# A change to a kernel

A Trainium2 kernel in raw Bass. Each change is traced through the code before it is run; then its result is given, and at the end why.

## The inputs

From the reference program:

~~~python
D_MODEL = 1024
BATCH = 1
SEQ = 256
DEPTH = 4
DEC_BATCH = 8
DEC_SEQ = 1
PAST_LEN = 256
PAGE_SIZE = 128
N_MIXERS = 3
N_LAYERS_A = (DEPTH + 2) // 3
N_LAYERS_B = (DEPTH + 1) // 3
N_LAYERS_C = DEPTH // 3
EPS = 1e-6
A_CHUNK = 128
A_HALF = 3 * D_MODEL
A_GROUPS = 8
A_GROUP_DIM = A_HALF // A_GROUPS
GLA_HEADS = 4
GLA_DK = D_MODEL // 2 // GLA_HEADS
GLA_DV = D_MODEL // GLA_HEADS
GLA_GATE_RANK = 16
GLA_GATE_NORM = 16.0
GLA_CHUNK = 64
GLA_PROJ = 2 * GLA_HEADS * GLA_DK + 2 * GLA_HEADS * GLA_DV + GLA_GATE_RANK
MOBA_HEADS = 16
MOBA_DH = D_MODEL // MOBA_HEADS
MOBA_BLOCK = 256
MOBA_TOPK = 3
MOBA_QBLK = 8
REL_BUCKETS = 32
REL_MAX_DIST = 128
D_FF = -(-8 * D_MODEL // (3 * 256)) * 256
kernel_name = "interleaved_sgu_gla_moba_decoder_step"
~~~

The reference program's inputs, by name, type and shape:

~~~text
x_prompt: float32 [1, 256, 1024]
x_sample: float32 [8, 1, 1024]
cache_k: float32 [1, 20, 128, 16, 64]
cache_v: float32 [1, 20, 128, 16, 64]
page_table: int32 [8, 2]
state_gla: float32 [1, 8, 4, 128, 256]
norm_mix: float32 [4, 1024]
norm_ffn: float32 [4, 1024]
norm_final: float32 [1024]
w_in_a: float32 [2, 1024, 6144]
ln_a_g: float32 [2, 3072]
ln_a_b: float32 [2, 3072]
w_s_a: float32 [2, 8, 128, 128]
b_s_a: float32 [2, 8, 128]
w_out_a: float32 [2, 3072, 1024]
w_in_b: float32 [1, 1024, 3088]
w_gate_b: float32 [1, 16, 512]
b_gate_b: float32 [1, 512]
gn_b: float32 [1, 256]
w_out_b: float32 [1, 1024, 1024]
w_in_c: float32 [1, 1024, 3072]
w_out_c: float32 [1, 1024, 1024]
rel_bias: float32 [32, 16]
w_up: float32 [4, 1024, 5632]
w_down: float32 [4, 2816, 1024]
~~~

## The kernel

This version passes the check below. Parts that the changes do not touch are left out, as marked.

~~~python
from contextlib import ExitStack
import concourse.bass as bass
from concourse import mybir
import numpy as np
F32 = mybir.dt.float32
F32R = mybir.dt.float32r
I32 = mybir.dt.int32
ALU = mybir.AluOpType
ACT = mybir.ActivationFunctionType
AX = mybir.AxisListType
P = 128
D = 1024
DC = D // P
SEQ = 256
NSAMP = 8
TOK = SEQ + NSAMP
NBLK = SEQ // P
DEPTH = 4
EPS = 1e-6
HALF = 3 * D
# ... lines 21 to 29 left out
NPAGES = 2
NPOOL = NSAMP * NPAGES * 5 // 4
BUCKETS = 32
MAXDIST = 128
STRIP = 3 * P - 1
NEG = -1e30
DFF = 2816
FC = DFF // P
KC = 8
PW = 256
SLOTS = 2
# ... lines 41 to 47 stand in the diff
def run_loop(eng, start, end, body, peel=False):
    if peel:
        body(start, True)
        start += 1
    if end - start == 1:
        body(start, False)
    elif start < end:
        with eng.Fori(start, end) as i:
            body(i, False)
# ... lines 57 to 60 left out
def chunk(tensor, m):
    return tensor[:, one(m), :].rearrange("p a t -> p (a t)")
class Steps:
    def __init__(self, sem, names):
        self.sem, self.names, self.at = sem, names, 0
# ... lines 66 to 73 left out
def make_plan():
    now = dict(piece=0, tile=0, norm=0, func=0, turn=0, act=0)
    phases = {}
    def add(name, **count):
# ... lines 78 to 80 left out
    add("load", tile=DC, norm=1)
    for layer in range(DEPTH):
        if layer % 3 == 0:
            add(("in", layer), piece=2 * HC // 2, tile=2 * HC, func=2 * HC, turn=HC)
            add(("mix", layer), act=HC)
            add(("out", layer), piece=4 * HC // KC, tile=DC, norm=1)
        else:
            turns = 2 * DC // 2 if layer % 3 == 1 else 3 * DC
            add(("in", layer), piece=3 * DC // 2, tile=3 * DC, func=turns, turn=turns)
            add(("mix", layer), act=DC)
            add(("out", layer), piece=DC // 2, tile=DC, norm=1)
        add(("up", layer), piece=FC, tile=2 * FC, func=FC, act=FC)
        add(("down", layer), piece=12, tile=DC, norm=int(layer < DEPTH - 1))
    add("final", tile=DC)
    return phases
def build(nc, A):
    ph = make_plan()
    with ExitStack() as ctx:
        def sem(name):
            return ctx.enter_context(nc.semaphore(name))
        allps = ctx.enter_context(nc.psum_tensor("banks", [P, 8, 512], F32))
        ps = [allps[:, b, :] for b in range(8)]
        SS = ps[4]
        TURN = [ps[5], ps[6]]
        start_of, top = {}, [16640]
        def sb(name, shape, dt=F32):
            size = int(np.prod(shape[1:])) * 4
            start_of[name] = top[0]
            top[0] += -(-size // 32) * 32
            return nc.alloc_sbuf_tensor_at(name, shape, dt, offset=start_of[name])
        def over(name, host, offset, shape, dt=F32):
            start_of[name] = start_of[host] + offset
            return nc.alloc_sbuf_tensor_at(name, shape, dt, offset=start_of[host] + offset)
        raw = sb("raw", [P, SLOTS, KC, PW])
        whi = sb("whi", [P, SLOTS, KC, PW], F32R)
        wlo = sb("wlo", [P, SLOTS, KC, PW], F32R)
        x = sb("x", [P, DC, TOK])
        xh = sb("xh", [P, DC, TOK], F32R)
        xl = sb("xl", [P, DC, TOK], F32R)
        xg = sb("xg", [P, 2, TOK])
        tbuf = sb("tbuf", [P, BANKS, TOK])
        gbuf = sb("gbuf", [P, BANKS, TOK])
        gs = sb("gs", [P, 2, TOK])
        abuf = sb("abuf", [P, 2, TOK])
# ... lines 125 to 131 stand in the diff
        own = sb("own", [P, NSAMP])
        head_of = sb("head_of", [P, MH])
        cols = sb("cols", [P, 70])
        w_rank = sb("w_rank", [P, DC, RANK])
        w_gate = sb("w_gate", [RANK, GH * DK])
        table = sb("table", [1, NSAMP * NPAGES], I32)
        lncols = sb("lncols", [P, 4 * HC])
        stats = sb("stats", [P, NBLK, 6, 6])
        moments = sb("moments", [P, NBLK, 2])
        lnstd = sb("lnstd", [P, NBLK])
        lninv = sb("lninv", [P, NBLK])
        lnshift = sb("lnshift", [P, NBLK])
        small = sb("small", [P, 16])
        eps = sb("eps", [P, 1])
        softs = sb("softs", [P, 2, 3, NBLK, 2])
        acth = sb("acth", [P, HC, TOK], F32R)
        actl = sb("actl", [P, HC, TOK], F32R)
        feat = sb("feat", [P, HC, TOK])
        vt = sb("vt", [P, NBLK, HALF])
        vts = sb("vts", [NSAMP, HALF])
        assert top[0] <= 229344, top[0]
        TAIL = DC * TOK * 4
        xin = over("xin", "vt", 0, [P, NBLK + 1, D])
        col_rows = over("col_rows", "vt", 4 * 3 * D, [70, P])
        ln_rows = over("ln_rows", "vt", 4 * 3 * D + 512, [4 * HC, P])
        ytok = over("ytok", "vt", 0, [P, NBLK + 1, D])
        yout = over("yout", "acth", 0, [P, NBLK + 1, D])
        gain_fin = over("gain_fin", "feat", 0, [P, D])
        x_sq = over("x_sq", "feat", 0, [P, DC, TOK])
        ws_nat = over("ws_nat", "acth", 0, [P, GROUPS, P])
        row_sum = over("row_sum", "acth", 4096, [P, GROUPS, P])
        ws_bias = over("ws_bias", "acth", 8192, [P, GROUPS, P])
        ln_shift = over("ln_shift", "actl", HC * (TOK - P) * 4, [P, HC, P])
        ws_t = over("ws_t", "gs", 0, [P, GROUPS, P])
        vs = over("vs", "vts", 0, [P, NSAMP, HC])
        vs_mid = over("vs_mid", "vts", 768, [P, NSAMP, HC])
        vs_sq = over("vs_sq", "vts", 1536, [P, NSAMP, HC])
        vs_out = over("vs_out", "vts", 2304, [P, NSAMP, HC])
# ... lines 170 to 185 left out
        loga = over("loga", "acth", TAIL, [P, GH, TOK])
        zt = over("zt", "acth", TAIL + 4224, [P, GH, TOK])
        decay = [over("decay0", "acth", TAIL + 4224, [P, GH, SEQ]),
                 over("decay1", "acth", TAIL + 8448, [P, GH, SEQ])]
        level_mask = over("level_mask", "gs", 0, [P, len(LEVELS), P], I32)
        rank_hi = over("rank_hi", "acth", TAIL + 12544, [P, DC, RANK], F32R)
        rank_lo = over("rank_lo", "acth", TAIL + 13056, [P, DC, RANK], F32R)
        gl = over("gl", "acth", TAIL + 13568, [RANK, TOK])
        ea = over("ea", "acth", TAIL + 14624, [P, GH, NSAMP])
        states = over("states", "actl", TAIL, [P, NSAMP // 2, GH, DV])
        v_row = over("v_row", "tbuf", 0, [P, 2, D])
        v_scratch = nc.dram_tensor("sample_values", [NSAMP, D], F32)
# ... lines 198 to 203 left out
        head_std = over("head_std", "acth", TAIL, [P, GH, TOK])
        s_fin = over("s_fin", "acth", TAIL + 4224, [P, GH, DV])
        strip = over("strip", "acth", TAIL, [P, MH, 2 * P])
        pages = over("pages", "actl", TAIL, [P, PAGE_SLOTS, D])
        q_row = over("q_row", "acth", 0, [P, 2, D])
        prod = over("prod", "actl", 0, [P, 2, D])
        relb = over("relb", "gs", 0, [BUCKETS, NSAMP, MH])
# ... lines 211 to 217 stand in the diff
        sbias = over("sbias", "xl", 7200, [P, SEQ + 1])
        ext = over("ext", "xh", 0, [P, D])
        new_qk = over("new_qk", "xh", 4096, [P, DC, NSAMP])
        new_z = over("new_z", "xh", 4352, [P, NSAMP, DC, 2])
        new_own = over("new_own", "xh", 4864, [P, NSAMP])
        new_p = over("new_p", "xh", 4896, [NSAMP, P])
        sp_tok = over("sp_tok", "xh", 5408, [P, NPAGES, NSAMP, 2 * MH])
        scratch = nc.dram_tensor("bias_by_distance", [MH, STRIP + 1], F32)
        q_scratch = nc.dram_tensor("sample_queries", [NSAMP, D], F32)
        raw_landed = [sem(f"raw_landed{s}") for s in range(SLOTS)]
        w_hi = sem("w_hi")
        w_lo = sem("w_lo")
        mm_done = sem("mm_done")
        tile_made = sem("tile_made")
        bank_read = sem("bank_read")
        gained = sem("gained")
# ... lines 234 to 240 stand in the diff
        func_done = sem("func_done")
        turned = sem("turned")
        unturned = sem("unturned")
        gs_done = sem("gs_done")
        a_done = sem("a_done")
        ah_done = sem("ah_done")
        al_done = sem("al_done")
# ... lines 248 to 278 left out
        stored = sem("stored")
# ... lines 280 to 292 left out
        fin_landed = sem("fin_landed")
        STORES = []
        def store(eng, out, src):
            eng.dma_start(out, src).then_inc(stored, 16)
# ... lines 297 to 315 left out
        def stream(sp, name):
            pieces, step, n = pieces_of(name)
            base, per = ph[name]["piece"], len(pieces)
            def body(i, shift, between=None):
                for t, (w, c, k, col) in enumerate(pieces):
                    need(sp, w_lo, 2 * per * i + 2 * (base + t - SLOTS + 1))
                    at = i * step + (col + shift)
                    columns = slice(at, at + PW) if isinstance(at, int) else bass.ds(at, PW)
                    sp.dma_start(raw[:, t % SLOTS, 0:k, :], w[:, c:c + k, columns])\
                        .then_inc(raw_landed[t % SLOTS], 16)
                    if between is not None:
                        sp_keys(sp, between + per * i + t)
            if name[0] == "out" and name[1] % 3:
                body(0, 0, ph[name]["piece"] - ph[("in", 2)]["piece"] if name[1] == 2 else None)
                (sp_states if name[1] == 1 else sp_pages)(sp)
                body(1, 0)
            elif name == ("in", 2):
                for i in range(n):
                    body(i, 0, 0)
            elif name[0] == "in" and name[1] % 3 == 0:
                run_loop(sp, 0, n // 2, lambda i, f: body(i, HALF), peel=base == 0)
                run_loop(sp, n // 2, n, lambda i, f: body(i, -HALF))
            else:
                run_loop(sp, 0, n, lambda i, f: body(i, 0))
        def split_hi(act, landed, used, slot, half, k):
            act.wait_ge(raw_landed[slot], landed)
            need(act, mm_done, used)
# ... lines 343 to 351 left out
        def split_next(eng, name, i, t, half, last=False):
            pieces, base = pieces_of(name)[0], ph[name]["piece"]
# ... lines 354 to 357 left out
            at = base + t
# ... lines 359 to 364 left out
        def tile_mms(pe, bank, slot, half, chunks, rh, rl, c0, depth):
            side = slice(half * P, half * P + P)
            for c in chunks:
                pe.matmul(bank[:, 0:TOK], whi[:, slot, c, side], rh[:, c0 + c, :],
                          start=(c0 + c == 0), stop=False)
                pe.matmul(bank[:, 0:TOK], whi[:, slot, c, side], rl[:, c0 + c, :],
                          start=False, stop=False)
                mm = pe.matmul(bank[:, 0:TOK], wlo[:, slot, c, side], rh[:, c0 + c, :],
# ... lines 373 to 389 stand in the diff
            out = TURN[j % 2]
            for b in range(NBLK):
                pe.transpose(out[:, b * P:(b + 1) * P], gbuf[:, j, b * P:(b + 1) * P], ident[:, :])
            pe.transpose(out[0:NSAMP, SEQ:SEQ + P], gbuf[:, j, SEQ:TOK], ident[:, :])\
                .then_inc(turned, 1)
        def pe_project(pe, name, start, end, turns_from=None, new_norm=None):
            at = ph[name]
# ... lines 397 to 402 left out
            def body(i, first):
                for t in range(2):
                    for half in range(2):
                        pe.wait_ge(w_lo, 4 * i + (2 * (p0 + t) + half + 1))
                        j = 2 * t + half
                        need(pe, bank_read, t0 + 4 * i + j - BANKS + 1)
                        if first and new_norm is not None and j == 0:
                            for c in range(DC):
                                pe.wait_ge(xl_done, DC * new_norm + c + 1)
                                mm = tile_mms(pe, ps[j], t, half, [c], xh, xl, 0, DC)
                        else:
                            mm = tile_mms(pe, ps[j], t, half, range(KC), xh, xl, 0, DC)
                        mm.then_inc(mm_done, 1)
                        if first and new_norm is not None and j == 0:
                            sum_squares(pe, new_norm)
                        if turns_from is not None and not (first and j == 0):
                            turn(i, j - 1)
            run_loop(pe, start, end, body, peel=turns_from is not None or new_norm is not None)
            if turns_from is not None:
                turn(end - 1, BANKS - 1)
        def pe_out(pe, name):
            at = ph[name]
# ... lines 425 to 427 left out
            acts = ph[("mix", name[1])] if name[0] == "out" else ph[("up", name[1])]
            def body(i, first):
                for t, (_, c0, k, _) in enumerate(pieces):
                    panel = t // (per // 2)
                    for half in range(2):
                        pe.wait_ge(w_lo, 2 * per * i + (2 * (at["piece"] + t) + half + 1))
                        j = 2 * panel + half
                        if c0 == 0:
                            need(pe, bank_read, at["tile"] + 4 * i + j - BANKS + 1)
                        if first and panel == 0 and half == 0:
                            for c in range(k):
                                pe.wait_ge(al_done, acts["act"] + c0 + c + 1)
                                mm = tile_mms(pe, ps[j], t % SLOTS, half, [c], acth, actl, c0, depth)
                        else:
                            mm = tile_mms(pe, ps[j], t % SLOTS, half, range(k), acth, actl, c0, depth)
                        mm.then_inc(mm_done, 1)
            run_loop(pe, 0, steps, body, peel=True)
        def mm_value(name, i, j):
            pieces = pieces_of(name)[0]
            per, p0 = len(pieces), ph[name]["piece"]
            each = per // 2
            return 2 * per * i + (2 * p0 + 2 * each * (j // 2) + 2 * (each - 1) + j % 2 + 1)
        def new_chunk_vector(dve, norm, gain, m, j, tile, tile_wait, add):
            dve.wait_ge(*tile_wait)
            if add:
                dve.tensor_tensor(chunk(x, m), chunk(x, m), ps[j % BANKS][:, 0:TOK],
                                  ALU.add).then_inc(bank_read, 1)
            else:
                dve.tensor_copy(chunk(x, m), ps[j % BANKS][:, 0:TOK]).then_inc(bank_read, 1)
            if norm is None:
                return
            need(dve, xl_done, DC * norm + m - 1)
            dve.wait_ge(bank_read, tile + 1)
            dve.tensor_scalar(xg[:, j % 2, :], chunk(x, m),
                              cols[:, one(m + gain)], None, ALU.mult).then_inc(gained, 1)
        def new_chunk_lo(dve, norm, m, j):
            dve.wait_ge(xh_done, DC * norm + m + 1)
            dve.tensor_tensor(chunk(xl, m), xg[:, j % 2, :],
                              chunk(xh, m).bitcast(F32), ALU.subtract).then_inc(xl_done, 1)
        def new_chunk_scalar(act, norm, m, j):
            act.wait_ge(gained, DC * norm + m + 1)
            act.activation(chunk(xh, m), xg[:, j % 2, :], ACT.Copy)\
                .then_inc(xh_done, 1)
        def gain_of(name):
# ... lines 472 to 474 left out
            return DC * (DEPTH + layer) if kind == "out" else DC * (layer + 1)
        def has_norm(name):
            return name != ("down", DEPTH - 1)
        def vector_out(dve, name):
            at = ph[name]
            per = len(pieces_of(name)[0])
            norm = at["norm"] if has_norm(name) else None
            def body(i, last):
                for t in range(per):
                    for half in range(2):
                        whole = t % (per // 2) == per // 2 - 1
                        j = 2 * (t // (per // 2)) + half
                        if whole:
                            new_chunk_vector(dve, norm, gain_of(name), 4 * i + j, j,
                                             at["tile"] + 4 * i + j,
                                             (mm_done, mm_value(name, i, j)), True)
                        if half == 0:
                            split_next(dve, name, i, t, half, last)
                        if whole and norm is not None:
                            new_chunk_lo(dve, norm, 4 * i + j, j)
                        if half == 1:
                            split_next(dve, name, i, t, half, last)
            if norm is None:
                body(0, False)
                body(1, True)
            else:
                run_loop(dve, 0, 2, lambda i, f: body(i, False))
        def scalar_out(act, name):
            at = ph[name]
            per = len(pieces_of(name)[0])
            def body(i, last):
                for t in range(per):
                    for half in range(2):
                        if half == 0:
                            split_next(act, name, i, t, half, last)
# ... lines 510 to 515 stand in the diff
                body(0, False)
# ... lines 517 to 537 stand in the diff
            act.activation(rms[:, :], SS[:, 0:TOK], ACT.Sqrt, scale=1.0 / D, bias=eps[:, :])\
                .then_inc(rms_done, 1)
        def vector_rinv(dve, norm):
            dve.wait_ge(rms_done, norm + 1)
            dve.reciprocal(rinv[:, :], rms[:, :]).then_inc(rinv_done, 1)
            dve.wait_ge(rinv_done, norm + 1)
        def vector_up(dve, layer):
            name = ("up", layer)
            at = ph[name]
            f0, a0, g0 = at["func"], at["act"], FC * layer
            def act_lo(i, j):
                dve.wait_ge(ah_done, a0 + 2 * i + j + 1)
                dve.tensor_tensor(chunk(actl, 2 * i + j), abuf[:, j, :],
                                  chunk(acth, 2 * i + j).bitcast(F32), ALU.subtract)\
                    .then_inc(al_done, 1)
            def body(i, first):
                if first:
                    vector_rinv(dve, at["norm"] - 1)
                for j in range(2):
                    need(dve, func_done, f0 + 2 * i + j - 1)
                    dve.wait_ge(mm_done, mm_value(name, i, j))
                    dve.tensor_tensor(tbuf[:, j, :], ps[j][:, 0:TOK], rinv[:, :], ALU.mult)\
                        .then_inc(bank_read, 1)
                    split_next(dve, name, i, 0, j)
                for j in range(2):
                    dve.wait_ge(func_done, f0 + 2 * i + j + 1)
                    dve.tensor_tensor(gs[:, j, :], gbuf[:, j, :], rinv[:, :], ALU.mult)\
                        .then_inc(gs_done, 1)
                for j in range(2):
                    dve.wait_ge(gs_done, g0 + 2 * i + j + 1)
                    dve.wait_ge(mm_done, mm_value(name, i, 2 + j))
                    need(dve, al_done, a0 + 2 * i + j - 1)
                    dve.tensor_tensor(abuf[:, j, :], ps[2 + j][:, 0:TOK], gs[:, j, :], ALU.mult)\
                        .then_inc(bank_read, 1)
                    if j == 1:
                        act_lo(i, 0)
                    split_next(dve, name, i, 1, j)
                act_lo(i, 1)
            run_loop(dve, 0, FC // 2, body, peel=True)
        def scalar_up(act, layer):
            name = ("up", layer)
            at = ph[name]
            t0, a0, g0 = at["tile"], at["act"], FC * layer
# ... lines 581 to 586 stand in the diff
                    if not first:
                        act.wait_ge(gs_done, g0 + 2 * i + j - 1)
                    act.activation(gbuf[:, j, :], tbuf[:, j, :], ACT.Silu).then_inc(func_done, 1)
                for j in range(2):
                    split_next(act, name, i, 1, j)
                    act.wait_ge(bank_read, t0 + 4 * i + 2 + j + 1)
                    act.activation(chunk(acth, 2 * i + j), abuf[:, j, :], ACT.Copy)\
                        .then_inc(ah_done, 1)
            run_loop(act, 0, FC // 2, body, peel=True)
# ... lines 596 to 617 left out
        def pe_load(pe):
# ... lines 619 to 622 left out
            for m in range(DC):
                need(pe, bank_read, m - BANKS + 1)
# ... lines 625 to 632 left out
        def vector_load(dve):
            dve.memset(eps[:, :], EPS).then_inc(ones_done, 1)
            dve.memset(ones[:, :], 1.0).then_inc(ones_done, 1)
# ... lines 636 to 649 left out
        def scalar_load(act):
            for half in range(2):
                split_hi(act, 16, 0, 0, half, KC)
            for m in range(DC):
                new_chunk_scalar(act, 0, m, m)
                act.activation(x_sq[:, m, :], x[:, m, :], ACT.Square).then_inc(x_sq_done, 1)
            for half in range(2):
                split_hi(act, 16, 0, 1, half, KC)
        def vector_in(dve, name, start, end, whole=False, sum_keys=False, first_of_phase=False):
            at = ph[name]
            def body(i, first):
                for t in range(2):
                    if first and first_of_phase and t == 0:
                        vector_rinv(dve, at["norm"] - 1)
                    for j in (2 * t, 2 * t + 1):
                        dve.wait_ge(mm_done, mm_value(name, i, j))
                        out = chunk(feat, 4 * i + j) if whole else tbuf[:, j, :]
                        if not whole:
                            need(dve, func_done, at["func"] + 4 * i + j - BANKS + 1)
                        dve.tensor_tensor(out, ps[j][:, 0:TOK], rinv[:, :], ALU.mult)\
                            .then_inc(bank_read, 1)
                        split_next(dve, name, i, t, j % 2)
                        if sum_keys:
                            at_b = MH * NPAGES * (i + (-start)) + MH * (j // 2)
                            vector_sum_keys(dve, SUMS * (i + (-start)) + j, j % 2,
                                            bass.ds(at_b, MH), j % NPAGES)
            run_loop(dve, start, end, body, peel=first_of_phase)
        def scalar_in(act, name, start, end, func, turns=False, first_of_phase=False):
            at = ph[name]
# ... lines 679 to 694 left out
            def body(i, first):
                for t in range(2):
                    if first and first_of_phase and t == 0:
                        scalar_rms(act, at["norm"] - 1)
                    for j in (2 * t, 2 * t + 1):
                        split_next(act, name, i, t, j % 2)
                        if func is None:
                            continue
                        act.wait_ge(bank_read, at["tile"] + 4 * i + j + 1)
                        need(act, turned, 4 * (i + (-start)) + (at["turn"] + j - BANKS + 1))
                        act.activation(gbuf[:, j, :], chunk(feat, 4 * i + j), func)\
                            .then_inc(func_done, 1)
                        if turns and not (first and j == 0):
                            finish_turn(i, j - 1)
            if turns:
                need(act, stored, 16 * (0, 0, 1)[name[1]])
            run_loop(act, start, end, body, peel=turns or first_of_phase)
# ... lines 712 to 717 left out
        SGU_VECTOR = ["first_w", "first_b", "sum", "mid", "sq", "var", "inv", "hat", "gain", "out",
# ... lines 719 to 734 left out
        def pool_sgu(pool, layer):
            s = sgu_number(layer)
            at = ph[("in", layer)]
# ... lines 738 to 743 left out
            pool.affine_select(out=ws_nat[:, :, :], in_=ws_nat[:, :, :], compare_op=ALU.is_ge,
                               fill=0.0, base=0, pattern=[[0, GROUPS], [-1, P]],
# ... lines 746 to 751 left out
        def pe_sgu(pe, layer, new_norm):
            s = sgu_number(layer)
            at = ph[("in", layer)]
            vs_all = vs[:, :, :].rearrange("p b c -> p (b c)")
            W_BANKS = [ps[7], ps[4]]
            def turn(m):
                pe.wait_ge(func_done, at["func"] + m + 1)
                need(pe, unturned, 2 * (at["turn"] + m - 1))
# ... lines 760 to 764 left out
            def mix(c):
                g = c // GC
                pe.wait_ge(ln_scaled, 2 * LN_STEPS * s + 2 * (c * P // LN_COLS) + 2)
                need(pe, mix_read, HC * s + c - 1)
# ... lines 769 to 772 left out
            for i in range(2 * HC):
                slot, half, j = i // 2 % SLOTS, i % 2, i % BANKS
                pe.wait_ge(w_lo, 2 * at["piece"] + i + 1)
                need(pe, bank_read, at["tile"] + i - BANKS + 1)
# ... lines 777 to 797 left out
                if i == 12:
                    pe.wait_ge(ws_ready, 2 * (s + 1))
                    for h in range(2):
                        pe.matmul(W_BANKS[h][:, :], ones[:, 0:P],
                                  ws_t[:, 4 * h:4 * h + 4, :].rearrange("p g t -> p (g t)"),
                                  start=True, stop=True).then_inc(rows_summed, 1)
                if i == HC:
                    pe.wait_ge(row_sum_done, 2 * (s + 1))
                    pe.wait_ge(vs_done, HC * (s + 1))
                    sgu_t.did(pe.matmul(ps[7][:, 0:NSAMP * HC], ones[:, 0:P], vs_all, start=True,
                                        stop=True, skip_group_check=True), ("sum", s))
                if i == HC + 2:
                    sgu_v.wait(pe, ("sq", s))
                    sgu_t.did(pe.matmul(ps[7][:, NSAMP * HC:2 * NSAMP * HC], ones[:, 0:P],
# ... lines 812 to 822 left out
        def vector_sgu(dve, layer):
            s = sgu_number(layer)
            at, acts = ph[("in", layer)], ph[("mix", layer)]
# ... lines 826 to 836 left out
            def sample_step(n):
                if n == 0:
                    wt(dve, ("sum", s))
                    did(dve.tensor_reduce(vs_sum[:, :], ps[7][:, 0:NSAMP * HC]
                                          .rearrange("p (b c) -> p b c", b=NSAMP), AX.X, ALU.add),
                        ("sum", s))
                    wv(dve, ("sum", s))
                    did(dve.scalar_tensor_tensor(out=vs_mid[:, :, :], in0=per_sample(vs_sum),
                                                 scalar=-1.0 / HALF, in1=vs[:, :, :], op0=ALU.mult,
                                                 op1=ALU.add), ("mid", s))
                if n == 1:
                    wv(dve, ("mid", s))
                    did(dve.tensor_tensor(vs_sq[:, :, :], vs_mid[:, :, :], vs_mid[:, :, :], ALU.mult),
                        ("sq", s))
                if n == 2:
                    wt(dve, ("var", s))
                    did(dve.tensor_reduce(vs_var[:, :], ps[7][:, NSAMP * HC:2 * NSAMP * HC]
                                          .rearrange("p (b c) -> p b c", b=NSAMP), AX.X, ALU.add),
                        ("var", s))
                if n == 3:
# ... lines 857 to 859 left out
                    did(dve.tensor_tensor(vs_out[:, :, :], vs_mid[:, :, :], per_sample(vs_inv),
                                          ALU.mult), ("hat", s))
                    wv(dve, ("hat", s))
                    did(dve.tensor_tensor(vs_out[:, :, :], vs_out[:, :, :],
                                          per_chunk(lncols[:, gain0:gain0 + HC]), ALU.mult),
                        ("gain", s))
                    wv(dve, ("gain", s))
                    did(dve.tensor_tensor(vs_out[:, :, :], vs_out[:, :, :],
                                          per_chunk(lncols[:, bias0:bias0 + HC]), ALU.add),
                        ("out", s))
                if n == 4:
                    wv(dve, ("out", s))
                    did(dve.tensor_tensor(vs_mix[:, :, :], vs_out[:, :, :],
                                          per_chunk(first_w[:, :, :].rearrange("p g k -> p (g k)")),
                                          ALU.mult), ("scaled", s))
                    wv(dve, ("scaled", s))
                    did(dve.tensor_tensor(vs_mix[:, :, :], vs_mix[:, :, :],
                                          per_chunk(first_b[:, :, :].rearrange("p g k -> p (g k)")),
                                          ALU.add), ("mix", s))
            def unmix(c):
                dve.wait_ge(mix_made, HC * s + c + 1)
                dve.wait_ge(shift_done, HC * s + c + 1)
                dve.scalar_tensor_tensor(
                    out=prompt_cols(vt, c), in0=MIX[c % 2][:, 0:SEQ].rearrange("p (b t) -> p b t", b=NBLK),
                    scalar=lncols[:, gain0 + c:gain0 + c + 1],
                    in1=ln_shift[:, c:c + 1, :].broadcast_to([P, NBLK, P]), op0=ALU.mult,
                    op1=ALU.add).then_inc(mix_read, 1)
            def gate(c):
                dve.wait_ge(func_done, at["func"] + HC + c + 1)
                dve.wait_ge(mix_read, HC * s + c + 1)
                u = feat[:, c, 0:SEQ].rearrange("p (b t) -> p b t", b=NBLK)
                dve.tensor_tensor(u, u, prompt_cols(vt, c), ALU.mult).then_inc(gated, 1)
                if c % 4 == 3 and c < 4 * VS_GROUPS or c >= 4 * VS_GROUPS:
# ... lines 893 to 895 left out
                    us = feat[:, lo:c + 1, SEQ:TOK]
                    dve.tensor_tensor(us, us, vs_mix[:, :, lo:c + 1].rearrange("p b c -> p c b"),
                                      ALU.mult).then_inc(vs_gated, 1)
            def low(c):
                dve.wait_ge(ah_done, acts["act"] + c + 1)
                dve.tensor_tensor(actl[:, c, :], feat[:, c, :], acth[:, c, :].bitcast(F32),
# ... lines 902 to 904 left out
            for i in range(2 * HC):
# ... lines 906 to 934 left out
                dve.tensor_tensor(tbuf[:, j, :], ps[j][:, 0:TOK], rinv[:, :], ALU.mult)\
                    .then_inc(bank_read, 1)
# ... lines 937 to 961 left out
        def scalar_sgu(act, layer):
# ... lines 963 to 969 left out
            def high(c):
# ... lines 971 to 974 left out
                act.activation(acth[:, c, :], feat[:, c, :], ACT.Copy).then_inc(ah_done, 1)
            scalar_rms(act, at["norm"] - 1)
            if layer:
                act.wait_ge(stored, 16 * 5)
            highs = gates = 0
            unmixed = 0
            for i in range(2 * HC):
# ... lines 982 to 992 left out
                act.wait_ge(bank_read, at["tile"] + i + 1)
# ... lines 994 to 998 left out
                else:
                    act.activation(feat[:, i - HC, :], tbuf[:, j, :], ACT.Gelu).then_inc(func_done, 1)
# ... lines 1001 to 1036 left out
        def pe_final(pe):
            at = ph["final"]["tile"]
            for m in range(DC):
                pe.wait_ge(bank_read, at + m - BANKS + 1)
                pe.wait_ge(bank_read, ph[("down", DEPTH - 1)]["tile"] + m + 1)
# ... lines 1042 to 1046 left out
        def vector_final(dve):
            base = DC
            for m in range(DC):
                dve.wait_ge(tile_made, base + m + 1)
# ... lines 1051 to 1054 left out
                dve.tensor_copy(ytok[:, 0:NBLK, side],
                                bank[:, 0:SEQ].rearrange("p (b t) -> p b t", b=NBLK))\
                    .then_inc(bank_read, 1)
            dve.wait_ge(y_done, DC)
            dve.wait_ge(bank_read, ph["final"]["tile"] + DC)
# ... lines 1060 to 1064 left out
            for b in range(NBLK + 1):
# ... lines 1066 to 1068 left out
                dve.scalar_tensor_tensor(out=yout[0:n, b, :], in0=ytok[0:n, b, :],
                                         scalar=small[0:n, 8 + b:9 + b], in1=gain_fin[0:n, :],
                                         op0=ALU.mult, op1=ALU.mult).then_inc(y_done, 1)
        def scalar_final(act):
            act.wait_ge(bank_read, ph["final"]["tile"] + DC)
# ... lines 1074 to 1078 left out
            for b in range(NBLK + 1):
                n = P if b < NBLK else NSAMP
                act.wait_ge(fsq_done, b + 1)
                act.activation(small[0:n, 4 + b:5 + b], small[0:n, b:b + 1], ACT.Sqrt,
                               scale=1.0 / D, bias=eps[0:n, :]).then_inc(fstd_done, 1)
# ... lines 1084 to 1124 left out
        def pe_gate(pe):
# ... lines 1126 to 1134 left out
            pe.wait_ge(rms_done, ph[("in", 1)]["norm"])
# ... lines 1136 to 1139 left out
        def pe_gla(pe):
            w = gla_v.wait
            pe.wait_ge(bank_read, G0["tile"])
# ... lines 1143 to 1145 left out
            pe.wait_ge(unturned, 2 * (ph[("in", 1)]["turn"] + DC))
# ... lines 1147 to 1196 left out
            for h in range(GH):
                gla_s.wait(pe, f"sq{2 * h + 1}")
# ... lines 1199 to 1250 left out
        def vector_gla(dve):
            did, wt = gla_v.did, gla_t.wait
            dve.wait_ge(mm_done, 2 * ph[("out", 1)]["piece"])
# ... lines 1254 to 1302 left out
            for i in range(DC):
# ... lines 1304 to 1315 left out
                dve.tensor_tensor(abuf[:, i % 2, :], feat[:, DC + i, :], feat[:, 2 * DC + i, :],
                                  ALU.mult).then_inc(a_done, 1)
# ... lines 1318 to 1338 left out
        def scalar_rank(act):
            act.wait_ge(gate_landed, 32)
            act.wait_ge(mm_done, 2 * ph[("in", 1)]["piece"])
# ... lines 1342 to 1354 left out
        def scalar_decay(act):
            did = gla_s.did
            act.wait_ge(bank_read, ph[("in", 1)]["tile"] + DC)
# ... lines 1358 to 1400 left out
        def pool_gla(pool):
            did, wv, ws, wt = gla_g.did, gla_v.wait, gla_s.wait, gla_t.wait
            pool.wait_ge(mm_done, 2 * ph[("in", 1)]["piece"])
# ... lines 1404 to 1438 left out
            pool.wait_ge(stored, 16)
        def sp_states(sp):
            state = A["state_gla"][0].rearrange("b h k v -> k b h v")
            out = A["gla_state_sample"][0].rearrange("b h k v -> k b h v")
            sp.wait_ge(mm_done, 2 * ph[("in", 1)]["piece"])
            for b in range(4):
                sp.dma_start(states[:, b], state[:, b]).then_inc(state_landed[b], 16)
            sp.wait_ge(unturned, 2 * (ph[("in", 1)]["turn"] + DC))
# ... lines 1447 to 1508 left out
        def pool_moba(pool):
            pool.wait_ge(mm_done, 2 * IN2["piece"])
            pool.wait_ge(ss_done, IN2["norm"])
# ... lines 1512 to 1516 left out
            pool.dma_start(q_scratch.ap(), vts[:, 0:D]).then_inc(scratch_landed, 16)
            pool.wait_ge(scratch_landed, 16)
            for b in range(2):
                pool.dma_start(q_row[:, b, :], q_scratch.ap()[b:b + 1, :].broadcast_to([P, D]))\
                    .then_inc(q_landed[b], 16)
            for n in range(NPG):
                b = n // NPAGES
# ... lines 1524 to 1527 left out
                pool.tensor_tensor(prod[:, n % 2, :], pages[:, n % PAGE_SLOTS, :],
                                   q_row[:, b % 2, :], ALU.mult).then_inc(keys_multiplied, 1)
# ... lines 1530 to 1538 left out
                if n % NPAGES == NPAGES - 1 and b + 2 < NSAMP:
                    pool.wait_ge(keys_multiplied, n + 1)
                    pool.dma_start(q_row[:, b % 2, :], q_scratch.ap()[b + 2:b + 3, :]
                                   .broadcast_to([P, D])).then_inc(q_landed[b % 2], 16)
            pool.wait_ge(unturned, 2 * (IN2["turn"] + 3 * DC))
            for name, at in (("k_new", D), ("v_new", 2 * D)):
                store(pool, A[name + "_prompt"][0, 0].rearrange("(b p) h d -> p b (h d)", p=P),
                      vt[:, :, at:at + D])
                store(pool, A[name + "_sample"][0].rearrange("b o h d -> (b o) (h d)"),
                      vts[:, at:at + D])
# ... lines 1549 to 1558 left out
        def sp_pages(sp):
            sp.wait_ge(table_landed, 16)
            for n in range(NPG - 2, 2 * NPG):
# ... lines 1562 to 1566 left out
                else:
                    moba_t.wait(sp, f"pv{(page - PAGE_SLOTS) // NPAGES}")
# ... lines 1569 to 1577 left out
        def vector_sum_keys(dve, n, slot, column, page):
            dve.wait_ge(keys_multiplied, n + 1)
            dve.tensor_reduce(sc[:, page, column], prod[:, slot, :]
                              .rearrange("p (h d) -> p h d", h=MH), AX.X, ALU.add)\
                .then_inc(keys_summed, 1)
        def pe_moba(pe):
            did, wv, ws = moba_t.did, moba_v.wait, moba_s.wait
            pe.wait_ge(bank_read, M0["tile"])
            for k in range(MP + 4):
                if k < MP:
                    if k:
                        wv(pe, f"lb{k - 1}")
                    for e in range(2):
                        r = slice(DH * e, DH * e + DH)
                        pe.matmul(SB[:, e, 0:SEQ], feat[r, k, P:SEQ], feat[r, DC + k, 0:SEQ],
                                  start=True, stop=True, skip_group_check=True)
                        mm = pe.matmul(SB[:, e, SEQ:SEQ + P], feat[r, k, 0:P], feat[r, DC + k, 0:P],
                                       start=True, stop=True, skip_group_check=True)
                    did(mm, f"s{k}")
                if k >= 4:
                    b = k - 4
                    if b == 0:
                        wv(pe, "np")
                        ws(pe, "spt1")
                        for e in range(2):
                            pe.matmul(ACC[:, e, :], new_p[:, :],
                                      vts[:, 2 * D + e * 512:2 * D + (e + 1) * 512], start=True,
                                      stop=False, skip_group_check=True)
                    r = slice(32 * (b // 2), 32 * (b // 2) + 32)
                    for pg in range(NPAGES):
                        n = NPAGES * b + pg
                        pe.wait_ge(values_landed[n % PAGE_SLOTS], 16 * (n // PAGE_SLOTS + 1))
                        for e in range(2):
                            mm = pe.matmul(ACC[r, e, :], sp_tok[:, pg, b, :],
                                           pages[:, n % PAGE_SLOTS, e * 512:(e + 1) * 512],
                                           start=False, stop=(b % 2 == 1 and pg == NPAGES - 1),
# ... lines 1614 to 1626 left out
                if 2 <= k < MP + 2:
# ... lines 1628 to 1633 left out
                    for e in range(2):
                        h, r = 2 * g + e, slice(DH * e, DH * e + DH)
                        v = [vt[:, b, 2 * D + h * DH:2 * D + (h + 1) * DH] for b in range(NBLK)]
# ... lines 1637 to 1644 left out
                if k == 0:
# ... lines 1646 to 1648 left out
                    did(pe.matmul(MISC[:, 384:385], new_z[:, :, :, :].rearrange("p b c e -> p (b c e)"),
                                  ones[:, 0:1], start=True, stop=True, skip_group_check=True), "zn")
                if k == 2:
                    wv(pe, "bs")
                    pe.wait_ge(keys_summed, NPG)
                    for pg in range(NPAGES):
                        mm = pe.transpose(MISC[:, pg * P:(pg + 1) * P], sc[:, pg, :], ident[:, :])
                    did(mm, "sct")
                if k == 3:
                    wv(pe, "spn")
                    for pg in range(NPAGES):
# ... lines 1660 to 1669 left out
        def vector_moba(dve):
            did, wt, ws = moba_v.did, moba_t.wait, moba_s.wait
            scale = DH ** -0.5
            dve.wait_ge(mm_done, 2 * ph[("out", 2)]["piece"])
            did(dve.memset(sp_tok[:, :, :, :], 0.0), "spz")
            did(dve.tensor_tensor(new_qk[:, :, :], feat[:, 0:DC, SEQ:TOK], feat[:, DC:2 * DC, SEQ:TOK],
                                  ALU.mult), "nk")
            moba_v.wait(dve, "nk")
            for e in range(2):
                did(dve.tensor_scalar(new_z[:, :, :, e], new_qk[:, :, :].rearrange("p c b -> p b c"),
                                      halves[:, e:e + 1], None, ALU.mult), f"z{e}")
            dve.wait_ge(strip_landed, 16)
            for k in range(MP + 5):
                if 1 <= k <= MP:
# ... lines 1684 to 1687 left out
                    for n, (lo, hi) in enumerate(BLOCKS):
                        inverse = softs[:, i, 2, n, :].unsqueeze(2).broadcast_to([P, 2, hi - lo])
                        did(dve.tensor_tensor(logit[:, i, :, lo:hi], logit[:, i, :, lo:hi], inverse,
                                              ALU.mult), f"n{'ab'[n]}{g}")
                if 3 <= k < MP + 3:
                    g = k - 3
                    wt(dve, f"o{g}")
                    did(dve.tensor_copy(feat[:, g, 0:SEQ], OB[:, 0:SEQ]), f"oc{g}")
                if k < MP:
# ... lines 1697 to 1700 left out
                    for n, (lo, hi) in enumerate(BLOCKS):
                        did(dve.scalar_tensor_tensor(
                            out=logit[:, i, :, lo:hi], in0=SB[:, :, lo:hi], scalar=scale,
                            in1=by_key(k, hi - lo), op0=ALU.mult, op1=ALU.add), f"l{'ab'[n]}{k}")
# ... lines 1705 to 1711 left out
                if k < 2:
                    left = -(-SUMS_LEFT // 2)
                    for n in range(NPG)[NPG - SUMS_LEFT:][k * left:(k + 1) * left]:
                        b = n // NPAGES
                        vector_sum_keys(dve, n, n % 2, slice(b * MH, (b + 1) * MH), n % NPAGES)
                if k == 2:
                    wt(dve, "sct")
                    did(dve.scalar_tensor_tensor(
                        out=slog[:, 0:SEQ], in0=MISC[:, 0:SEQ], scalar=scale, in1=sbias[:, 0:SEQ],
                        op0=ALU.mult, op1=ALU.add), "sl")
                    did(dve.scalar_tensor_tensor(
                        out=slog[:, SEQ:SEQ + 1], in0=MISC[:, 384:385], scalar=scale,
                        in1=sbias[:, SEQ:SEQ + 1], op0=ALU.mult, op1=ALU.add), "sln")
# ... lines 1725 to 1727 left out
                if k == 3:
# ... lines 1729 to 1731 left out
                    did(dve.tensor_scalar(slog[:, :], slog[:, :], small[:, 2:3], None, ALU.mult),
                        "spn")
                    moba_v.wait(dve, "spn")
                    did(dve.tensor_scalar(new_own[:, :], own[:, :], slog[:, SEQ:SEQ + 1], None,
                                          ALU.mult), "own")
# ... lines 1737 to 1739 left out
                if k >= 5:
                    c = k - 5
                    ws(dve, f"hi{c}")
                    did(dve.tensor_tensor(actl[:, c, 0:SEQ], feat[:, c, 0:SEQ],
                                          acth[:, c, 0:SEQ].bitcast(F32), ALU.subtract), f"lo{c}")
            wt(dve, f"pv{NSAMP - 1}")
            did(dve.tensor_tensor(ext[:, :].rearrange("p (h d) -> p h d", h=MH),
                                  ACC[:, :, :].rearrange("p e (h d) -> p (e h) d", d=DH),
                                  head_of[:, :].unsqueeze(2).broadcast_to([P, MH, DH]), ALU.mult),
                "ext")
            wt(dve, "os")
            did(dve.tensor_copy(feat[:, 0:DC, SEQ:TOK], MISC[:, 0:DC * NSAMP]
                                .rearrange("p (c b) -> p c b", c=DC)), "os")
            dve.wait_ge(ah_done, M0["act"] + DC)
            dve.tensor_tensor(actl[:, 0:DC, SEQ:TOK], feat[:, 0:DC, SEQ:TOK],
                              acth[:, 0:DC, SEQ:TOK].bitcast(F32), ALU.subtract).then_inc(al_done, DC)
        def scalar_moba(act):
            did, wt, wv = moba_s.did, moba_t.wait, moba_v.wait
            for k in range(MP + 4):
# ... lines 1759 to 1777 left out
                if k == 3:
                    wt(act, "pnt")
                    for e in range(2):
                        did(act.activation(
                            sp_tok[:, :, e::2, MH * e:MH * e + MH],
                            MISC[:, 0:SEQ].rearrange("p (g b e h) -> p g b e h", g=NPAGES, e=2, h=MH)
                            [:, :, :, e, :], ACT.Copy), f"spt{e}")
                if k >= 4:
                    c = k - 4
                    wv(act, f"oc{c}")
                    did(act.activation(acth[:, c, 0:SEQ], feat[:, c, 0:SEQ], ACT.Copy), f"hi{c}")
            wv(act, "os")
            act.activation(acth[:, 0:DC, SEQ:TOK], feat[:, 0:DC, SEQ:TOK], ACT.Copy)\
# ... lines 1791 to 1793 left out
        def _(sp):
            sp_input(sp)
            for layer in range(DEPTH):
                for kind in ("in", "out", "up", "down"):
                    stream(sp, (kind, layer))
        @block.gpsimd
        def _(pool):
            pool_setup(pool)
            for layer in range(DEPTH):
                if layer % 3 == 0:
                    pool_sgu(pool, layer)
                elif layer % 3 == 1:
                    pool_gla(pool)
                else:
                    pool_moba(pool)
                if layer == DEPTH - 1:
# ... lines 1810 to 1818 stand in the diff
        @block.scalar
        def _(act):
            scalar_setup(act)
            scalar_load(act)
            for layer in range(DEPTH):
                name = ("in", layer)
                if layer % 3 == 0:
                    scalar_sgu(act, layer)
# ... lines 1827 to 1839 left out
                scalar_out(act, ("down", layer))
            scalar_final(act)
        @block.tensor
        def _(pe):
            pe_load(pe)
            for layer in range(DEPTH):
                name = ("in", layer)
                new_norm = ph[name]["norm"] - 1
# ... lines 1848 to 1861 left out
                pe_project(pe, ("up", layer), 0, FC // 2, new_norm=ph[("up", layer)]["norm"] - 1)
                pe_out(pe, ("down", layer))
            pe_final(pe)
        @block.vector
        def _(dve):
            vector_load(dve)
            for layer in range(DEPTH):
# ... lines 1869 to 1884 left out
                vector_out(dve, ("down", layer))
# ... lines 1886 to 1911 left out
_OUTS = [("y_prompt", (1, SEQ, D)), ("y_sample", (NSAMP, 1, D)),
# ... lines 1913 to 1931 left out
~~~

## The check

Each version is built for the chip and then run in the instruction-level simulator with its race detector on. The run must end, and the outputs must be finite and agree with the reference within bounds. A version can fail by a data race, a semaphore race, a deadlock, NaN or inf, wrong values, a read of memory that it has not written, or a refusal by the build. The simulator fills memory that was never written with NaN and refuses most reads of bytes that still belong to an earlier tile.

## Change 1, to the kernel above

~~~diff
--- before.py
+++ after.py
@@ -41,7 +41,6 @@
 BANKS = 4
 PAGE_SLOTS = 4
 NORM_STEPS = 4
-SQ_STEPS = 2 * DC + 1
 def need(eng, sem, value):
     if not isinstance(value, int) or value > 0:
         eng.wait_ge(sem, value)
@@ -125,7 +124,7 @@
         rms = sb("rms", [P, TOK])
         rinv = sb("rinv", [P, TOK])
         sqsum = sb("sqsum", [P, TOK])
-        sq = sb("sq", [P, TOK])
+        sc_room = sb("sc_room", [P, TOK])
         ones = sb("ones", [P, SEQ])
         ident = sb("ident", [P, P])
         halves = sb("halves", [P, 2])
@@ -211,7 +210,7 @@
         of_strip = over("of_strip", "gs", 512, [BUCKETS, STRIP + 1])
         rows = over("rows", "gs", 2048, [MH, STRIP + 1])
         of_past = over("of_past", "sqsum", 0, [BUCKETS, SEQ + 1])
-        sc = over("sc", "sq", 0, [P, NPAGES, P])
+        sc = over("sc", "sc_room", 0, [P, NPAGES, P])
         logit = over("logit", "tbuf", 0, [P, 2, 2, 3 * P])
         prob_t = over("prob_t", "xl", 0, [P, 2, 2, 3 * P])
         slog = over("slog", "xl", 6144, [P, SEQ + 1])
@@ -234,7 +233,6 @@
         xh_done = sem("xh_done")
         xl_done = sem("xl_done")
         x_sq_done = sem("x_sq_done")
-        sq_done = sem("sq_done")
         ss_done = sem("ss_done")
         rms_done = sem("rms_done")
         rinv_done = sem("rinv_done")
@@ -373,17 +371,12 @@
                                start=False, stop=(c0 + c == depth - 1))
             return mm
         def sum_squares(pe, norm):
-            if norm == 0:
-                pe.wait_ge(x_sq_done, DC)
-                for c in range(DC):
-                    mm = pe.matmul(SS[:, 0:TOK], ones[:, 0:P], x_sq[:, c, :], start=(c == 0),
-                                   stop=(c == DC - 1))
-                mm.then_inc(ss_done, 1)
-                return
-            pe.wait_ge(sq_done, SQ_STEPS * norm)
+            pe.wait_ge(x_sq_done, DC * (norm + 1))
             need(pe, rms_done, norm)
-            pe.matmul(SS[:, 0:TOK], ones[:, 0:P], sqsum[:, :], start=True, stop=True)\
-                .then_inc(ss_done, 1)
+            for c in range(DC):
+                mm = pe.matmul(SS[:, 0:TOK], ones[:, 0:P], x_sq[:, c, :], start=(c == 0),
+                               stop=(c == DC - 1))
+            mm.then_inc(ss_done, 1)
         def turn_tile(pe, turn, func, j):
             pe.wait_ge(func_done, func + 1)
             need(pe, unturned, 2 * (turn - 1))
@@ -510,6 +503,8 @@
                         if has_norm(name) and t % (per // 2) == per // 2 - 1:
                             j = 2 * (t // (per // 2)) + half
                             new_chunk_scalar(act, at["norm"], 4 * i + j, j)
+                            act.activation(chunk(x_sq, 4 * i + j), chunk(x, 4 * i + j), ACT.Square)\
+                                .then_inc(x_sq_done, 1)
                         if half == 1:
                             split_next(act, name, i, t, half, last)
             if not has_norm(name):
@@ -517,21 +512,6 @@
                 body(1, True)
             else:
                 run_loop(act, 0, 2, lambda i, f: body(i, False))
-        def pool_squares(pool, name):
-            at = ph[name]
-            norm = at["norm"]
-            base = SQ_STEPS * (norm - 1)
-            need(pool, ss_done, norm)
-            pool.memset(sqsum[:, :], 0.0).then_inc(sq_done, 1)
-            for_tiles = at["tile"]
-            def body(m, first):
-                pool.wait_ge(bank_read, m + (for_tiles + 1))
-                pool.tensor_tensor(sq[:, :], chunk(x, m), chunk(x, m), ALU.mult)\
-                    .then_inc(sq_done, 1)
-                pool.wait_ge(sq_done, 2 * m + (base + 2))
-                pool.tensor_tensor(sqsum[:, :], sqsum[:, :], sq[:, :], ALU.add).then_inc(sq_done, 1)
-                pool.wait_ge(sq_done, 2 * m + (base + 3))
-            run_loop(pool, 0, DC, body)
         def scalar_rms(act, norm):
             act.wait_ge(ss_done, norm + 1)
             need(act, rinv_done, norm)
@@ -581,6 +561,8 @@
             def body(i, first):
                 if first:
                     scalar_rms(act, at["norm"] - 1)
+                    if layer == 1:
+                        act.wait_ge(stored, 16)
                 for j in range(2):
                     split_next(act, name, i, 0, j)
                     act.wait_ge(bank_read, t0 + 4 * i + j + 1)
@@ -1810,9 +1792,6 @@
                     pool.wait_ge(al_done, ph[("mix", layer)]["act"] + HC)
                     pool.dma_start(gain_fin[:, :], A["norm_final"].rearrange("(o d) -> o d", o=1)
                                    .broadcast_to([P, D])).then_inc(fin_landed, 16)
-                pool_squares(pool, ("out", layer))
-                if layer < DEPTH - 1:
-                    pool_squares(pool, ("down", layer))
             pool_final(pool)
             pool.wait_ge(stored, 16 * len(STORES))
             pool.wait_ge(vs_stored, 16 * 4)
~~~

### Trace

1. The diff, in order.
- `SQ_STEPS` is deleted.
- Buffer `sq` becomes `sc_room`, same shape. `sc` is laid over `sc_room`.
- Semaphore `sq_done` is deleted.
- `sum_squares` in PE now always waits `x_sq_done` for `DC * (norm + 1)`, then runs eight matmuls into `SS` (`ps[4]`) from `x_sq[:, c, :]`.
- `scalar_out` gains a Square of `chunk(x, m)` into `chunk(x_sq, m)`, incrementing `x_sq_done`.
- `pool_squares` is deleted with its `ss_done`, `bank_read` and `sq_done` waits.
- `scalar_up` gains `act.wait_ge(stored, 16)` for layer 1.
- The two Pool calls of `pool_squares` after each layer's work go.

2. Names and space. `sc_room` is [P, 264] fp32, 1056 bytes. `sc` is [P, 2, 128] fp32, 1024 bytes, so it fits. The top of the allocation does not move. `sqsum` stays allocated as host of `of_past`. No printed use of `sq`, `sq_done` or `SQ_STEPS` survives. The rename closes.

3. Are the semaphore counts right? `scalar_load` gives `x_sq_done` 8 increments. Each `scalar_out` with a norm adds two trips of four, 8 more.
- Norm 0: PE waits 8.
- Norm 1, after ("out", 0): 16.
- Norm 7, after ("down", 2): 64.
The plan counts 1 at load, 4 outs and 3 downs, which is 8 norms and 64 increments in all. ("down", 3) is excluded by `has_norm(name)`. Only Activation increments this semaphore, so no two engines can meet a wait with different increments.

4. Could PE and Activation deadlock? PE calls `sum_squares` after the first tile of the next phase. That tile has already waited `xl_done` for all eight chunks. The squares need only `gained`, and Activation issues them before `scalar_rms`. Nothing in their path waits for `ss_done` of the same norm, so no cycle appears.

5. Is the Square's input ready? `new_chunk_scalar` waits `gained` at `DC * norm + m + 1`. The Vector instruction behind that count follows `dve.wait_ge(bank_read, tile + 1)`, the completion of the add into `chunk(x, m)`. Activation therefore reads a finished chunk. The next write of x comes in the following `vector_out`, whose matmuls depend on work after `rinv`, hence after `rms_done`, `ss_done` and all `x_sq_done`. The read of x is ordered before it.

6. Operands. The Square reads and writes SBUF fp32. The matmul takes fp32 `ones[:, 0:P]` and `x_sq`, 264 columns, 1056 bytes, inside one 2 KiB bank. The start flag is set at c = 0 only, and no other matmul falls between the eight, so the has-written rule on the Trainium skill's PSUM page is kept. `need(pe, rms_done, norm)` orders the new write of `SS` after the previous Sqrt read.

7. The riskier matter: `x_sq` is `over("x_sq", "feat", 0, [P, DC, TOK])`, bytes 0 to 8448 of `feat`. Before, it was written only at load. Now it is written in seven phases, so every tenant of those bytes has to be checked.

8. ("out", 0): is `feat` still being read? Six pieces per trip, k = 8. The first whole tile is at t = 2, half 0. PE in the first tile waited `al_done` for all 24 chunks, and `low(c)` makes `actl` from `feat` before that increment. `mm_done` leads to Vector's add, `gained`, then the Square. All reads of `feat` for the activations are over. The same argument serves ("out", 2), where `al_done` rises by DC after the last `feat` read. GLA's deciding lines are left out, though `al_done` closes its result chunks the same way.

9. Is `x_sq` overwritten before PE reads it? In ("in", 1) and ("in", 2) Vector writes `chunk(feat, 4 * i + j)` only after `vector_rinv`, which needs `rms_done` and so `ss_done`. In ("in", 3) `scalar_sgu` calls `scalar_rms` first, waiting `ss_done`. The up phase does not write `feat`. Both orders hold.

10. Removed Pool ordering at layer 1. `pool_gla` ends with `pool.wait_ge(stored, 16)`, and the old squares carried this to PE and Activation. `s_fin` lies over `acth` at TAIL + 4224, reached by `scalar_up` at chunk 8 and above. The added `act.wait_ge(stored, 16)` stands before the first copy into `acth`. The later `act.wait_ge(stored, 16 * 5)` fits one store here and four in MoBA, so 16 is this store in full. Pool's store precedes its own wait and depends on nothing in the up phase, so this closes.

11. The other tenant of `feat` at 0: `gain_fin = over("gain_fin", "feat", 0, [P, D])`, bytes 0 to 4096. In layer 3 Pool runs `pool.wait_ge(al_done, ph[("mix", layer)]["act"] + HC)` and then DMAs `norm_final` into `gain_fin`. What holds the new Square off those bytes? In ("out", 3), `has_norm` is true. The Square at m = 0 writes bytes 0 to 1056, m = 1 the next 1056, and m = 3 runs from 3168 to 4224. Four of the eight chunks overlap `gain_fin`.

12. Is there an order between them? Activation's chain is `al_done` (24 chunks), PE's third piece, `mm_done`, Vector, `gained`, Square. Pool's chain is `al_done`, DMA, `fin_landed`. Both start from the same `al_done` and never meet. Neither printed `scalar_out` nor `new_chunk_scalar` nor `split_next`'s callers wait `fin_landed`, and the diff adds no such wait. Before the change no instruction wrote `feat` in this span, so the early load was harmless.

13. Consequence in values. If the DMA lands first, the Squares replace the final gain, and `yout` in `vector_final` multiplies by x squared. If it lands during or after them, the sum for norm 7's predecessor may take gain values instead. ("down", 3) has no norm, so it writes no further squares. Either way the two writes are unordered.

14. Remaining: MoBA's `sc` now has no competing Pool writer. Pool entering layer 3's `pool_sgu` lacks the old squares' waits. Its own opening waits are left out, so nothing is claimed there.

15. Weighing. Counts, operands, PSUM and the GLA store close. The certain fault is in layer 3: a DMA write of `gain_fin` and Activation's write of `x_sq` touch the same bytes with no order on any schedule. The race detector should meet this in ("out", 3), before the outputs could be compared and found wrong. The forecast is a data race, with wrong values behind it.

Verdict before the run: it fails with a data race (chance of passing: 3 in 100).

### Result

The version failed with a data race.

~~~text
RaceCondition: Single-core race (core 0)
WRITE(x_sq_93) without proper synchronization with prior op WRITE(gain_fin_92) that updates fin_landed to 16, but this WRITE only waited on fin_landed >= 0. The prior op is SDMA packets on SWDGE queue 0 (qPoolDynamic) engines 0,1,2,3,4,5,6,7,8,9,10,11,12,13,14,15 (#37 on engine 0).
Prior Instruction I-1503 :  PL DMACopy wait:S[al_done]>=130 out=[dt.float32@gain_fin_92_set:[[1024, 128], [1, 1024]]] in=[dt.float32@in_norm_final_set:[[0, 128], [1, 1024]]] queue=qPoolDynamic mode=Copy oob_is_err=True cce_op=AluOpType.bypass single_packet=False ant_dge_precooked=False  update:S[fin_landed]+=16
Current Instruction I-4073 : ACT Activation out=[dt.float32@x_sq_93_set:R[Activation_tmp_4071][[2112, 128], [1, 264]]] in=[dt.float32@x_52_set:R[Activation_tmp_4069][[2112, 128], [1, 264]], 0, 1, 0] func=ActivationFunctionType.Square  update:S[x_sq_done]++1
~~~

## Trying a fix

Steps 11 and 12 found it: I-1503, Pool's DMA into `gain_fin`, waits only `al_done` >= 130, and I-4073, Activation's Square into `x_sq`, waited `fin_landed` >= 0. The DMA must follow PE's last read of `x_sq`, which `ss_done` at 8 marks; delaying Activation instead would leave the gain overwritten.

~~~diff
--- before.py
+++ after.py
@@ -1791,4 +1791,5 @@
                 if layer == DEPTH - 1:
                     pool.wait_ge(al_done, ph[("mix", layer)]["act"] + HC)
+                    pool.wait_ge(ss_done, ph[("up", layer)]["norm"])
                     pool.dma_start(gain_fin[:, :], A["norm_final"].rearrange("(o d) -> o d", o=1)
                                    .broadcast_to([P, D])).then_inc(fin_landed, 16)
~~~

The plan gives `ph[("up", 3)]["norm"]` as 8, and the eighth `ss_done` follows all 64 squares and the matmuls that read them. ("down", 3) writes no squares, so the gain then stays. PE needs nothing from Pool to reach that count, so no deadlock appears. The remaining risk is the left-out final phase, whose Pool lines may have leaned on the removed waits; the run stopped before reaching it. Chance of passing: 88 in 100.

The patched version passed the check.

The run bears out that it is enough for the DMA to follow PE's reads of `x_sq`; the patched version was not run on a chip. The patch cures the fault. It gives up overlap: the gain's DMA can no longer start while ("out", 3) runs, and the kept `al_done` wait is now implied. "PE needs nothing from Pool to reach that count" is too wide: nothing from Pool after the new wait is what holds.

## Why change 1 failed

Two writes to the same bytes need an order between them, by the message; the DMA page of the Trainium skill says that a DMA's completion semaphore tells when its data has landed. In the passing kernel the early load was safe because `x_sq` was written only at load, and later squares went to Pool's separate `sq`.

On a chip the result could be wrong too (not run): squares written after the DMA would replace the whole final gain that `vector_final` reads.

The trace in hindsight. The forecast was right. Steps 11 and 12 decided it, with the very pair that the message names.

Step 3 is false in "Norm 7, after ("down", 2): 64". The load takes norm 0, so ("down", 2) makes norm 6, with a wait of 56, and ("out", 3) makes norm 7, with 64. Step 13 repeats the slip in "the sum for norm 7's predecessor": the sum at risk is norm 7's own.

Step 10 is false in "reached by `scalar_up` at chunk 8 and above". `s_fin` starts at 8448 + 4224 = 12672, which is chunk 12, and ends within chunk 15.

Steps 8 (GLA) and 14 touch left-out lines and say so. The pass of the patched version settles for the simulator the doubts on counts, `x_sq` reuse and the `stored` wait.

To carry over. When a change makes a buffer that was written only at load be written again in later phases, list every name laid over the same bytes, DMA destinations included, and find for each what orders its accesses with the new write and with the reads of what that write leaves.
